# A change to a kernel

A Trainium2 kernel in raw Bass. Each change is traced through the code before it is run; then its result is given, and at the end why.

## The inputs

From the reference program:

~~~python
D_MODEL = 1024
BATCH = 1
SEQ = 512
DEPTH = 1
DEC_BATCH = 8
DEC_SEQ = 4
PAST_LEN = 4096
PAGE_SIZE = 128
N_META = 16
D_CONF = D_MODEL
CONF_K = 31
D_INNER = 2 * D_MODEL
SSM_HEAD_DIM = 64
SSM_HEADS = D_INNER // SSM_HEAD_DIM
SSM_GROUPS = 8
SSM_STATE = 128
SSM_K = 4
CONV_DIM = D_INNER + 2 * SSM_GROUPS * SSM_STATE
SSD_CHUNK = 128
SSM_NORM_GROUPS = SSM_GROUPS
N_GATES = 2
N_IN = 2 * D_CONF + D_INNER + CONV_DIM + SSM_HEADS + N_GATES * D_MODEL
N_EXPERT_GROUPS = 4
EXPERTS_PER_GROUP = 8
N_EXPERTS = N_EXPERT_GROUPS * EXPERTS_PER_GROUP
TOP_K_INNER = 2
D_EXPERT = D_MODEL // 4
EPS = 1e-6
kernel_name = "hybrid_conformer_ssd_hmoe_step"
~~~

The reference program's inputs, by name, type and shape:

~~~text
x_prompt: float32 [1, 512, 1024]
x_sample: float32 [8, 4, 1024]
state_conf_conv: float32 [1, 8, 30, 1024]
state_ssm_conv: float32 [1, 8, 3, 4096]
state_ssm: float32 [1, 8, 32, 64, 128]
meta_tokens: float32 [16, 1024]
norm_mix_w: float32 [1, 1024]
w_in: float32 [1, 1024, 10272]
conf_dw_w: float32 [1, 31, 1024]
conf_dw_b: float32 [1, 1024]
conf_ln_g: float32 [1, 1024]
conf_ln_b: float32 [1, 1024]
conf_out_w: float32 [1, 1024, 1024]
conf_out_b: float32 [1, 1024]
ssm_conv_w: float32 [1, 4, 4096]
ssm_conv_b: float32 [1, 4096]
dt_bias: float32 [1, 32]
a_log: float32 [1, 32]
d_skip: float32 [1, 32]
ssm_norm_w: float32 [1, 2048]
ssm_out_w: float32 [1, 2048, 1024]
gate_b: float32 [1, 2048]
w_o: float32 [1, 1024, 1024]
norm_ffn_w: float32 [1, 1024]
router_group_w: float32 [1, 1024, 4]
router_group_b: float32 [1, 4]
router_expert_w: float32 [1, 1024, 32]
router_expert_b: float32 [1, 32]
exp_w1: float32 [1, 32, 1024, 256]
exp_w3: float32 [1, 32, 1024, 256]
exp_w2: float32 [1, 32, 256, 1024]
norm_final_w: float32 [1024]
~~~

## The kernel

This version passes the check below. Parts that the changes do not touch are left out, as marked.

~~~python
from contextlib import ExitStack, contextmanager
import concourse.bass as bass
from concourse import mybir
F32 = mybir.dt.float32
F32R = mybir.dt.float32r
U32 = mybir.dt.uint32
ALU = mybir.AluOpType
ACT = mybir.ActivationFunctionType
AX_X = mybir.AxisListType.X
P = 128
D = 1024
KD = D // P
NSAMP, TSAMP = 8, 4
META, SEQ = 16, 512
SAMP = NSAMP * TSAMP
PROMPT = META + SEQ
T = SAMP + PROMPT
CK, SK = 31, 4
G = 8
# ... lines 20 to 23 left out
DI = 2 * D
# ... lines 25 to 29 left out
W_GV, W_GG, W_Z, W_X, W_B, W_C = 0, D, 2 * D, 4 * D, 6 * D, 7 * D
W_DT, W_GATE = 8 * D, 8 * D + NH
R_CW, R_CB, R_LG, R_LB, R_OB = 0, CK, CK + 1, CK + 2, CK + 3
R_NW = CK + 4
R_X, R_BC = CK + 6, CK + 16
# ... lines 35 to 37 left out
UO = 208
USPLIT = 512 - UO
# ... lines 40 to 43 left out
U_TILES = 10
BLOCKS = 10
U_OF = list(range(BLOCKS))
class Steps:
    def __init__(self, eng, sem):
        self.eng, self.sem, self.base, self.n = eng, sem, 0, 0
    def link(self, ins):
        ins.then_inc(self.sem, 1)
        self.n += 1
        self.eng.wait_ge(self.sem, self.base + self.n)
# ... lines 54 to 60 left out
def semaphores(nc):
    held = []
    def sem(name):
        held.append(nc.alloc_semaphore(name=name))
        return held[-1]
# ... lines 66 to 76 stand in the diff
    w_in = A["w_in"][0]
    with ExitStack() as ctx:
        def sb(name, shape, dt=F32):
            return ctx.enter_context(nc.sbuf_tensor(name, shape, dt))
        sem = ctx.enter_context(semaphores(nc))
        xh, xl = sb("xh", [P, KD, T], F32R), sb("xl", [P, KD, T], F32R)
        wh, wl = sb("wh", [P, RING, KD, P], F32R), sb("wl", [P, RING, KD, P], F32R)
        wdh, wdl = sb("wdh", [P, KD, NH], F32R), sb("wdl", [P, KD, NH], F32R)
        ring = sb("ring", [P, RING, KD, P])
        aout = sb("aout", [P, T])
        yout = sb("yout", [P, 2, T])
        eps = sb("eps", [P, 1])
        xin = keep["x1"][:, :, :]
        scr = xin.rearrange("p t d -> p (t d)")
        h0 = scr[:, 0:2048].rearrange("p (i b n) -> p i b n", i=2, b=NSAMP)
        h0T = scr[:, 2048:4096].rearrange("p (i b m) -> p i b m", i=2, b=NSAMP)
        Bblk = scr[0:SAMP, 4096:5120].rearrange("p (b n) -> p b n", b=NSAMP)
# ... lines 94 to 96 left out
        ssmrow = keep["wraw"][0:NSAMP * (SK - 1), :, :].rearrange("p a c -> p (a c)")
        wdt = stage[:, 3 * D:3 * D + KD * NH].rearrange("p (k m) -> p k m", k=KD)
        stC = sb("stC", [P, KD, NSAMP * (CK - 1)])
        stS = sb("stS", [P, 32, NSAMP * (SK - 1)])
# ... lines 101 to 105 left out
        Bm = sb("Bm", [SAMP, NSAMP])
# ... lines 107 to 121 left out
        th = sb("th", [P, 2, T])
        a_p = sb("a_p", [P, CK - 1 + PROMPT])
        a_s = sb("a_s", [P, NSAMP, CK - 1 + TSAMP])
        cacc = sb("cacc", [P, T])
        ybuf = sb("ybuf", [P, 2, T])
        zc = sb("zc", [P, 2, T])
        Ed = sb("Ed", [P, 2, T])
        ds0 = sb("ds0", [1, NH])
        dsrow = cv[0:1, :, :].rearrange("p q t -> p (q t)")[:, 0:DI]
# ... lines 131 to 139 left out
        xdt = sb("xdt", [P, 2, HG, HD])
        xtl = sb("xtl", [P, 2, HG, HD])
        hT = sb("hT", [P, HG, HD])
# ... lines 143 to 152 stand in the diff
        pS, pT, pC, pY = (ctx.enter_context(nc.psum_tensor(n, [P, 512], F32)) for n in ("pS", "pT", "pC", "pY"))
        turn = (pT, pS)
        s_xt = [sem(f"s_x{t}") for t in range(len(TILES))]
        s_nmix, s_crow, s_conf, s_ssm, s_wdt, s_dtb = map(
            sem, ("s_nmix", "s_crow", "s_conf", "s_ssm", "s_wdt", "s_dtb"))
        s_w = [sem(f"s_w{i}") for i in range(RING)]
        s_xh, s_xl, s_wdh, s_wdl, s_wh, s_wld, s_ast, s_yst, s_wraw = map(
            sem, ("s_xh", "s_xl", "s_wdh", "s_wdl", "s_wh", "s_wld", "s_ast", "s_yst", "s_wraw"))
        s_h0, s_early = sem("s_h0"), sem("s_early")
        s_st_conf, s_st_h, s_st_pk, s_st_pa, s_st_hp = map(
            sem, ("s_st_conf", "s_st_h", "s_st_pk", "s_st_pa", "s_st_hp"))
        s_zero, s_const, s_eps, s_sqrt, s_xs, s_fill, s_fillfree, s_cs = map(
            sem, ("s_zero", "s_const", "s_eps", "s_sqrt", "s_xs", "s_fill", "s_fillfree", "s_cs"))
        s_dtp, s_dtT, s_dtt, s_dte, s_dtl, s_a, s_tp, s_te, s_gd = map(
            sem, ("s_dtp", "s_dtT", "s_dtt", "s_dte", "s_dtl", "s_a", "s_tp", "s_te", "s_gd"))
        s_gc, s_u, s_ufree, s_raw, s_st, s_conv, s_thx, s_cv = map(
            sem, ("s_gc", "s_u", "s_ufree", "s_raw", "s_st", "s_conv", "s_thx", "s_cv"))
        s_cum, s_cumt, s_dect, s_decw, s_dec, s_gcb, s_R = map(
# ... lines 171 to 173 left out
        s_ga, s_cconv, s_z, s_yz, s_sq2, s_rec, s_yn = map(
            sem, ("s_ga", "s_cconv", "s_z", "s_yz", "s_sq2", "s_rec", "s_yn"))
        s_h0t, s_h0tev, s_Bblk, s_hs, s_hnew = map(sem, ("s_h0t", "s_h0tev", "s_Bblk", "s_hs", "s_hnew"))
        s_pk, s_out, s_outev = map(sem, ("s_pk", "s_out", "s_outev"))
        s_ident, s_expA, s_stc, s_sts, s_g, s_gst = map(
            sem, ("s_ident", "s_expA", "s_stc", "s_sts", "s_g", "s_gst"))
        s_cvs, s_ths, s_sum, s_root = map(sem, ("s_cvs", "s_ths", "s_sum", "s_root"))
        s_sqs, s_part = sem("s_sqs"), sem("s_part")
        s_csum, s_ds0, s_dsr, s_settled = sem("s_csum"), sem("s_ds0"), sem("s_dsr"), sem("s_settled")
        c_dve, c_act, c_pool = map(sem, ("c_dve", "c_act", "c_pool"))
        block = ctx.enter_context(nc.Block())
        def settled(eng):
            eng.sem_inc(s_settled, 1)
        def low_done(eng, g, k):
            eng.wait_ge(s_wld, BLOCKS * g + k + 1)
        def split_next(g, k):
            return (g, k + RING) if k + RING < BLOCKS else (g + 1, k + RING - BLOCKS)
        def multiplied(eng, g, k):
            eng.wait_ge(s_u, U_TILES * g + U_OF[k] + 2)
# ... lines 193 to 195 left out
        def _(sp):
            def w_block(g, k):
                first = [W_X + 2 * P * g, W_X + 2 * P * g + P, W_B + P * g, W_C + P * g, W_GV + P * g,
# ... lines 199 to 211 left out
            sp.dma_start(crow[0:CK, :], A["conf_dw_w"][0]).then_inc(s_crow, 16)
# ... lines 213 to 217 left out
            for i in range(2):
                dst = crow[R_X + 5 * i:R_X + 5 * i + 5, :].rearrange("r (g c) -> r g c", g=G)
                src = cw[:, 0:DI].rearrange("k (g i c) -> i k g c", i=2, g=G)[i]
                sp.dma_start(dst[0:SK], src).then_inc(s_crow, 16)
                src = cb[:, 0:DI].rearrange("k (g i c) -> i k g c", i=2, g=G)[i]
                sp.dma_start(dst[SK:SK + 1], src).then_inc(s_crow, 16)
                r = R_BC + 5 * i
                sp.dma_start(crow[r:r + SK, :], cw[:, DI + D * i:DI + D * i + D]).then_inc(s_crow, 16)
                sp.dma_start(crow[r + SK:r + SK + 1, :], cb[:, DI + D * i:DI + D * i + D]).then_inc(s_crow, 16)
                dst = crow[R_NW + i:R_NW + i + 1, :].rearrange("r (g c) -> r g c", g=G)
                src = A["ssm_norm_w"].rearrange("k (g i c) -> i k g c", i=2, g=G)[i]
                sp.dma_start(dst, src).then_inc(s_crow, 16)
# ... lines 230 to 236 left out
            def states_in(g):
                sp.wait_ge(s_xl, 2 * len(TILES))
                sp.wait_ge(s_st_h, 32 * g + 1)
                src = A["state_ssm"][0].rearrange("b (g i h) p n -> g i (h p) b n", i=2, h=2)
                for i in range(2):
                    sp.dma_start(h0[:, i], src[g, i]).then_inc(s_h0, 16)
            def decays_in(g):
                if isinstance(g, int) and g == 0:
                    sp.wait_ge(s_decw, 16)
                else:
                    sp.wait_ge(s_hnew, 4 * g + 1)
# ... lines 248 to 250 left out
                rows = keep["decay"][0].rearrange("(g h) t -> g (h t)", g=G)[g]
                sp.dma_start(stage[:, 0:HG * T], rows.partition_broadcast(P)).then_inc(s_dec, 16)
                for h in range(2):
                    for i in range(2):
# ... lines 255 to 282 stand in the diff
                settled(sp)
                sp.dma_start(keep["aconv"][g], aout[:, :]).then_inc(s_ast, 16)
            def blocks(g, ks):
# ... lines 286 to 289 left out
            def group(g, last=False):
                if isinstance(g, int) and g == 0:
                    blocks(g, range(RING, RING + 2))
                    sp.dma_start(O["new_conf_sample"][0][:, 0:CK - 1 - TSAMP, :],
                                 A["state_conf_conv"][0][:, TSAMP:CK - 1, :]).then_inc(s_st_conf, 16)
                    blocks(g, range(RING + 2, 8))
                    decays_in(g)
                else:
# ... lines 298 to 300 left out
                    results_out(g - 1)
# ... lines 302 to 304 left out
                if not isinstance(g, int) or g > 0:
# ... lines 306 to 312 left out
            for n in range(2):
                sp.dma_start(keep["wraw"][:, n, :].rearrange("p (k n) -> p k n", n=P),
                             A["ssm_out_w"][0].rearrange("(k p) n -> p k n", p=P)[:, :, P * n:P * n + P])\
                    .then_inc(s_wraw, 16)
            def early(n):
# ... lines 318 to 340 stand in the diff
            for started in (s_st_h, s_pe1, s_pe2, s_yn, s_u, s_g, s_cconv, s_conv, s_y, s_hs, s_T,
                            s_out, s_hnew, s_ufree, s_pk, s_xtl, s_W, s_L,
                            s_gst, s_st_pk, s_st_pa, s_st_hp, s_outev, s_ast, s_yst):
                pool.sem_inc(started, 1)
            k = Steps(pool, c_pool)
            for m in (U, SL, ones, Ub, SLb, Bm):
# ... lines 347 to 356 left out
            Ub3 = Ub[:, :].rearrange("k (b r) -> k b r", b=NSAMP)
            mask(Ub3, ALU.is_ge, 0, [[TSAMP, NSAMP], [1, TSAMP]], -1)
# ... lines 359 to 368 left out
            pool.memset(a_p[:, 0:CK - 1], 0.0).then_inc(s_const, 1)
            pool.wait_ge(s_cs, 1)
            with pool.Fori(0, G) as g:
# ... lines 372 to 378 left out
                for q, m in enumerate((2 * g, 2 * g + 1, G * 2 + g, G * 3 + g)):
                    pool.tensor_copy(raw_s[:, q, 0:SK - 1, :],
                                     stS[:, m, :].rearrange("p (b r) -> p r b", b=NSAMP)).then_inc(s_sts, 1)
# ... lines 382 to 385 left out
                pool.tensor_copy(gcum[:, :, :], cums[:, :, bass.ds(HG * g, HG)]).then_inc(s_gd, 1)
                pool.tensor_copy(gdt[:, :, :], dtt[:, :, bass.ds(HG * g, HG)]).then_inc(s_gd, 1)
# ... lines 388 to 392 left out
                pool.tensor_copy(a_s[:, :, 0:CK - 1],
                                 stC[:, g, :].rearrange("p (b r) -> p b r", b=NSAMP)).then_inc(s_stc, 1)
# ... lines 395 to 430 left out
        def u_cols(i, a, b):
            return pu[i % 2][:, UO + a:UO + b]
        @block.scalar
        def _(act):
# ... lines 435 to 441 left out
            def rms(t):
# ... lines 443 to 446 left out
                act.activation(ss[0:S, t:t + 1], ss[0:S, t:t + 1], ACT.Sqrt, scale=1.0 / D,
                               bias=eps[0:S, :]).then_inc(s_sqrt, 1)
# ... lines 449 to 513 left out
            def root(g):
                for r in range(2):
                    act.wait_ge(s_sum, 2 * g + r + 1)
                    act.activation(zc[:, 0, 280 * r:280 * r + 280], turn[r][:, 0:280], ACT.Ln,
                                   scale=1.0 / (2 * P), bias=eps[:, :]).then_inc(s_root, 1)
                act.wait_ge(s_root, 2 * g + 2)
                act.activation(zc[:, 1, :], zc[:, 0, :], ACT.Exp, scale=-0.5).then_inc(s_rec, 1)
            def group(g, is_first=False, is_last=False):
# ... lines 522 to 528 left out
                def raw(q):
# ... lines 530 to 541 left out
                    act.activation(cv[:, q, SAMP:T], u_cols(q, SAMP, T), ACT.Identity, scale=gc[:, r + SK - 1:r + SK],
                                   bias=gc[:, r + SK:r + SK + 1]).then_inc(s_raw, 1)
# ... lines 544 to 579 left out
                def decay(j):
                    ci = ORDER[j]
                    c, S = CHUNKS[ci]
                    L = Lx[:, j % 2]
# ... lines 584 to 587 left out
                    for h in range(HG):
                        last = act.activation(L[0:S, h, 0:S], cumB[0:S, h, c:c + S], ACT.Relu,
                                              bias=gcum[0:S, ci, h:h + 1], scale=-1.0)
                    last.then_inc(s_R, 1)
                    act.wait_ge(s_R, 6 * g + j + 1)
                    act.activation(L[0:S, :, 0:S], L[0:S, :, 0:S], ACT.Exp, scale=-1.0).then_inc(s_L, 1)
# ... lines 594 to 598 left out
                act.activation(zc[:, 1, :], u_cols(1, 0, T), ACT.Tanh, scale=0.5).then_inc(s_ufree, 1)
                def rows(j):
                    ci = ORDER[j]
                    S = CHUNKS[ci][1]
                    src, dst = turn[j % 2], Tt[:, j % 2]
# ... lines 604 to 609 left out
                    for h in range(HG):
                        act.activation(xdt[0:S, j % 2, h, :], src[0:S, HD * h:HD * h + HD], ACT.Copy,
                                       scale=gdt[0:S, ci, h:h + 1])
                    if S == P:
                        act.activation(dst.rearrange("s a t -> s (a t)"), src[:, 2 * P:4 * P], ACT.Copy).then_inc(s_T, 1)
                    else:
                        act.activation(dst[0:S, 0, :], src[0:S, 2 * P:3 * P], ACT.Copy)
                        act.activation(dst[0:S, 1, 0:S], src[0:S, 3 * P:3 * P + S], ACT.Copy).then_inc(s_T, 1)
                def z(i):
# ... lines 619 to 622 left out
                    act.activation(th[:, i, :], u_cols(i, 0, T), ACT.Tanh, scale=0.5).then_inc(s_z, 1)
                    act.activation(zc[:, i, :], u_cols(i, 0, T), ACT.Copy).then_inc(s_ufree, 1)
                def gate(i):
# ... lines 626 to 629 left out
                    act.activation(gbuf[:, :], u_cols(i, 0, T), ACT.Tanh, bias=gc[:, R_GB + i:R_GB + i + 1],
                                   scale=0.5).then_inc(s_g, 1)
                    act.wait_ge(s_g, 2 * g + i + 2)
                    act.sem_inc(s_ufree, 1)
                    act.dma_start(keep["gates"][i, g], gbuf[:, :]).then_inc(s_gst, 16)
                def h0_copy(r):
                    act.wait_ge(s_h0t, 4 * g + r + 1)
                    act.wait_ge(s_pe2, 6 * g + 1)
                    act.activation(h0T[:, r // 2, 4 * (r % 2):4 * (r % 2) + 4, :].rearrange("p b m -> p (b m)"),
                                   turn[r % 2][:, :], ACT.Copy).then_inc(s_h0tev, 1)
# ... lines 640 to 642 left out
                rows(0)
                rows(1)
                z(0)
                for j in (2, 3):
                    decay(j)
                    rows(j)
                z(1)
                for j in (4, 5):
                    decay(j)
                    rows(j)
# ... lines 653 to 657 left out
                act.activation(th[:, :, :], ybuf[:, :, :], ACT.Square).then_inc(s_sq2, 1)
                gate(1)
            group(0, is_first=True)
# ... lines 661 to 667 stand in the diff
        def _(pe):
            fill_no = [0]
            def fill(parts):
# ... lines 671 to 732 left out
            def states_added(g, r):
                pe.wait_ge(s_Bblk, g + 1)
                if r < 2:
                    pe.wait_ge(s_h0tev, 4 * g + r + 3)
                else:
                    pe.wait_ge(s_hnew, 4 * g + r)
                i, q = r // 2, r % 2
                pe.matmul(turn[r % 2][:, :], xtl[0:SAMP, 1, 2 * i:2 * i + 2, :],
                          Bblk[:, 4 * q:4 * q + 4, :], start=True, stop=True).then_inc(s_hs, 1)
            def closing(g):
                pe.wait_ge(s_y, 6 * g + 6 + 1)
                pe.wait_ge(s_pk, 7 * g + 7 + 1)
                for q in range(4):
                    last = pe.transpose(pC[0:27, P * q:P * q + P], pk[:, q, :], ident[:, :])
                last.then_inc(s_out, 1)
                for i in range(2):
                    pe.transpose(pY[:, P * i:P * i + P], hT[:, 2 * i:2 * i + 2, :].rearrange("n h p -> n (h p)"), ident[:, :])
# ... lines 750 to 759 stand in the diff
                U0 = U_TILES * g
                def free(r):
                    if r:
                        pe.wait_ge(s_ufree, U0 + r)
                    elif not is_first:
                        pe.wait_ge(s_ufree, U0)
                def block(k, first=0, end=KD):
                    r = U_OF[k]
                    if first == 0:
                        free(r)
                        low_done(pe, g, k)
                    for j in range(first, end):
                        for n, (w, x) in enumerate(((wh, xh), (wh, xl), (wl, xh))):
                            for a, b in ((0, USPLIT), (USPLIT, T)):
                                last = pe.matmul(u_cols(r, a, b), w[:, k % RING, j, :], x[:, j, a:b],
# ... lines 775 to 777 left out
                def stage1(j):
# ... lines 779 to 783 left out
                    if j < 2:
                        pe.wait_ge(s_hnew, 4 * g + 1)
                        if not is_first:
                            pe.wait_ge(s_root, 2 * g)
# ... lines 788 to 795 left out
                def stage2(j):
# ... lines 797 to 801 left out
                    pe.wait_ge(s_outev, 3 * g + 1)
# ... lines 803 to 814 left out
                def samples(r):
                    i, q = r // 2, r % 2
                    pe.wait_ge(s_h0tev, 4 * g + r + 1)
# ... lines 818 to 825 left out
                def states_turned(r):
# ... lines 827 to 830 left out
                    else:
                        pe.wait_ge(s_h0tev, 4 * g + r - 1)
# ... lines 833 to 897 left out
                block(9, 7)
                samples(3)
# ... lines 900 to 912 stand in the diff
            def stt(out, in0, scalar, in1, op0=ALU.mult, op1=ALU.add):
                return dve.scalar_tensor_tensor(out=out, in0=in0, scalar=scalar, in1=in1, op0=op0, op1=op1)
            dve.memset(eps[:, :], EPS).then_inc(s_eps, 1)
# ... lines 916 to 987 left out
            def conf_taps(g, js):
                for j in js:
# ... lines 990 to 995 left out
                    if j == 0:
                        bias = gc[:, R_CB:R_CB + 1]
# ... lines 998 to 1006 left out
            def states_new(g, rs):
                for r in rs:
                    dve.wait_ge(s_hs, 4 * g + r + 2)
                    dve.wait_ge(s_h0t, 4 * g + 4)
                    for b in range(4):
                        bb, i = 4 * (r % 2) + b, r // 2
                        last = stt(h0[:, i, bb, :], h0[:, i, bb, :],
                                   Ed[:, i, TSAMP * bb + TSAMP - 1:TSAMP * bb + TSAMP],
                                   turn[r % 2][:, P * b:P * b + P])
                    last.then_inc(s_hnew, 1)
            def squares_joined(g):
                dve.wait_ge(s_sq2, g + 1)
                dve.tensor_tensor(th[:, 0, :], th[:, 0, :], th[:, 1, :], ALU.add).then_inc(s_sqs, 1)
# ... lines 1020 to 1028 left out
            def scaled(g):
                dve.wait_ge(s_rec, g + 1)
                dve.wait_ge(s_yst, 16 * g + 1)
                for i in range(2):
                    stt(yout[:, i, :], ybuf[:, i, :], gc[:, R_NW + i:R_NW + i + 1], zc[:, 1, :],
                        ALU.mult, ALU.mult).then_inc(s_yn, 1)
            def group(g, is_first=False, is_last=False):
                def ssm_samples():
# ... lines 1037 to 1045 left out
                    bias = taps[:, :, SK].unsqueeze(2).unsqueeze(3).broadcast_to([P, 4, TSAMP, NSAMP])
# ... lines 1047 to 1068 left out
                def stage1(j):
# ... lines 1070 to 1072 left out
                    rows, L = Tt[:, j % 2], Lx[:, j % 2]
# ... lines 1074 to 1146 left out
                dve.wait_ge(s_ufree, U_TILES * g + 6 + 1)
                dve.wait_ge(s_stc, g + 1)
                dve.wait_ge(s_gcb, g + 1)
                dve.wait_ge(s_pk, 7 * g + 1)
                dve.wait_ge(s_cconv, g + 1)
                stt(a_s[:, :, CK - 1:], zc[:, 1, 0:SAMP].rearrange("p (b r) -> p b r", b=NSAMP), 1.0,
                    zc[:, 0, 0:SAMP].rearrange("p (b r) -> p b r", b=NSAMP), ALU.add, ALU.mult).then_inc(s_ga, 1)
                stt(a_p[:, CK - 1:], zc[:, 1, SAMP:T], 1.0, zc[:, 0, SAMP:T], ALU.add, ALU.mult).then_inc(s_ga, 1)
# ... lines 1155 to 1169 left out
                dve.wait_ge(s_ufree, U_TILES * g + 8 + 1)
                k.link(stt(zc[:, :, :], th[:, :, :], 1.0, zc[:, :, :], ALU.add, ALU.mult))
                taps(3)
                if not is_last:
                    split(g + 1, 0)
                taps(2)
# ... lines 1176 to 1181 stand in the diff
                    dve.tensor_scalar(cacc[:, 0:SAMP], csum[:, :], gc[:, R_CB:R_CB + 1], None, ALU.add).then_inc(s_part, 1)
                if not is_last:
                    split(g + 1, 1)
                assert next(ahead, None) is None
            group(0, is_first=True)
            with dve.Fori(0, G - 2) as g1:
                k.enter(g1, DVE_STEPS)
# ... lines 1189 to 1197 stand in the diff
NE, NGR, EPG, DE = 32, 4, 8, 256
SLOT = 128
PAIRS = 2 * (SAMP + SEQ)
# ... lines 1201 to 1205 left out
def mixer(nc, A, O, keep):
    cs, x1, ones = keep["cs"], keep["x1"], keep["ones"]
    with ExitStack() as ctx:
        def sb(name, shape, dt=F32):
            return ctx.enter_context(nc.sbuf_tensor(name, shape, dt))
        sem = ctx.enter_context(semaphores(nc))
        SSM, CONF, WO = KD, KD // 2, 4
        wraw = keep["wraw"]
        vh, vl = sb("vh", [P, 2, 2 * D], F32R), sb("vl", [P, 2, 2 * D], F32R)
        yh, yl = sb("yh", [P, 2 * KD, T], F32R), sb("yl", [P, 2 * KD, T], F32R)
        ah, al, mh, ml = yh[:, 0:KD, :], yl[:, 0:KD, :], yh[:, KD:, :], yl[:, KD:, :]
        YR = 3
        yraw = sb("yraw", [P, YR, 2, T])
# ... lines 1219 to 1225 stand in the diff
        gated = mg[:, KD - 1, 0:CK - 1 + PROMPT]
        ss2 = sb("ss2", [P, 8])
        pm = [ctx.enter_context(nc.psum_tensor(f"pm{i}", [P, 1024], F32)) for i in range(2)]
# ... lines 1229 to 1231 left out
        s_yr = [sem(f"m_yr{i}") for i in range(YR)]
        s_g = [sem(f"m_g{i}") for i in range(4)]
        s_xr, s_p, s_stat, s_mean, s_cen, s_sq, s_inv, s_root, s_tan, s_act, s_ya, s_gfree, s_mg, s_o, \
# ... lines 1235 to 1241 stand in the diff
        c_dve = sem("m_dve")
        block = ctx.enter_context(nc.Block())
        def cols(ps, a, b):
            return ps[:, UO + a:UO + b]
        def y_rows(n):
            return early_rows(x1, n) if n < EARLY else yraw[:, n % YR]
        def yr_count(n):
            return 16 * ((n - EARLY) // YR + 1)
# ... lines 1250 to 1256 left out
        def slot_done(eng, m):
            if m < SSM:
                eng.wait_ge(s_p, m + 1)
            elif m < SSM + CONF:
                eng.wait_ge(s_p, SSM + 2 * (m - SSM) + 2)
            elif m == SSM + CONF:
                eng.wait_ge(s_wo, 1)
            else:
                eng.wait_ge(s_o, NT)
        @block.sync
        def _(sp):
            def weights(m):
# ... lines 1269 to 1278 left out
                dst = wraw[:, m % 2, :].rearrange("p (k n) -> p k n", k=src.shape[1])
                sp.dma_start(dst, src).then_inc(s_w[m % 2], 16)
            for n in range(EARLY, KD):
                if n >= EARLY + YR:
                    sp.wait_ge(s_yl, n - YR + 1)
# ... lines 1284 to 1299 stand in the diff
                    pool.wait_ge(s_gfree, n - 3)
                pool.dma_start(gt[:, n % 4, :], keep["gates"][1 - n // KD, n % KD]).then_inc(s_g[n % 4], 16)
        @block.tensor
        def _(pe):
            def sum_block(ps, j, rhs):
                for a, b in ((0, USPLIT), (USPLIT, T)):
                    last = pe.matmul(cols(ps, a, b), ones[:, :], rhs[:, a:b], start=(j == 0), stop=(j == KD - 1))
                return last
            def product(r, m, w_cols, hi, lo, K, split_sem, per):
# ... lines 1309 to 1314 left out
                for j in range(K):
                    if m == 0 and j % 4 == 0:
                        if j < 12:
                            pe.wait_ge(s_vl0, j // 4 + 1)
# ... lines 1319 to 1327 left out
            for n in range(SSM):
                product(n, n, lambda j: slice(P * j, P * j + P), yh, yl, 2 * KD, s_yl, 2)
                if n == 1:
                    pe.wait_ge(s_ac, 32)
                    pe.wait_ge(s_taps, 1)
# ... lines 1333 to 1335 left out
                if n == 2:
                    for j in range(KD):
                        pe.wait_ge(s_sq, j + 1)
                        sum_block(po, j, sq[:, j % 2, :]).then_inc(s_sqf, 1)
# ... lines 1340 to 1361 left out
        def _(act):
            def high(m):
# ... lines 1364 to 1366 left out
                act.activation(vh[:, m % 2, :], wraw[:, m % 2, :], ACT.Copy).then_inc(s_vh, 1)
            for n in range(KD):
                if n % 2 == 0:
                    act.activation(vh[:, 0, quarter(n // 2)], wraw[:, 0, quarter(n // 2)],
                                   ACT.Copy).then_inc(s_vh0 if n < KD - 2 else s_vh, 1)
                if n >= EARLY:
# ... lines 1373 to 1376 left out
            high(3)
            act.wait_ge(s_stat, 1)
# ... lines 1379 to 1384 stand in the diff
            high(4)
            act.wait_ge(s_inv, 1)
            act.activation(rs[:, :], rr[:, :], ACT.Sqrt).then_inc(s_root, 1)
            for j in range(KD):
# ... lines 1389 to 1391 left out
                act.activation(sq[:, j % 2, :], aconv[:, j, :], ACT.Tanh, scale=0.5).then_inc(s_tan, 1)
                if j % 2 == 1:
                    high(5 + j // 2)
            for j in range(KD):
                act.wait_ge(s_act, j + 1)
                act.wait_ge(s_p, SSM)
                act.activation(ah[:, j, :], aconv[:, j, :], ACT.Copy).then_inc(s_ah, 1)
# ... lines 1399 to 1402 left out
            for n in range(KD):
# ... lines 1404 to 1406 left out
                act.activation(ya[:, n % 2, :], cols(pm[n % 2], 0, T), ACT.Identity, scale=0.5,
                               bias=cs[:, n, R_OB:R_OB + 1]).then_inc(s_ya, 1)
# ... lines 1409 to 1424 left out
        def _(dve):
# ... lines 1426 to 1430 left out
            def low(m):
                dve.wait_ge(s_vh, m + 1)
                rest(vl[:, m % 2, :], wraw[:, m % 2, :], vh[:, m % 2, :]).then_inc(s_vl, 1)
# ... lines 1434 to 1438 left out
            for n in range(KD):
                if n % 2 == 0:
                    if n < KD - 2:
                        dve.wait_ge(s_vh0, n // 2 + 1)
                    else:
                        dve.wait_ge(s_vh, 1)
                    q = quarter(n // 2)
                    rest(vl[:, 0, q], wraw[:, 0, q], vh[:, 0, q]).then_inc(s_vl0 if n < KD - 2 else s_vl, 1)
                dve.wait_ge(s_yh, n + 1)
                if n == 1:
                    dve.wait_ge(keep["s_ylast"], 16)
                rest(yl[:, 2 * n:2 * n + 2, :], y_rows(n), yh[:, 2 * n:2 * n + 2, :]).then_inc(s_yl, 1)
            low(1)
            dve.wait_ge(s_ac, 32)
            for j in range(CK - TRAIL, CK):
                acc = aconv[:, KD - 1, SAMP:T]
                ins = stt(acc, gated[:, j:j + PROMPT], cs[:, KD - 1, R_CW + j:R_CW + j + 1], acc)
                if j == CK - 1:
                    ins.then_inc(s_taps, 1)
# ... lines 1458 to 1463 left out
            for j in range(KD):
                dve.tensor_tensor(aconv[:, j, :], aconv[:, j, :], mean[:, :], ALU.subtract).then_inc(s_cen, 1)
# ... lines 1466 to 1470 left out
            dve.wait_ge(s_root, 1)
# ... lines 1472 to 1485 left out
            for j in range(KD):
                dve.wait_ge(s_ah, j + 1)
                rest(al[:, j, :], aconv[:, j, :], ah[:, j, :]).then_inc(s_al, 1)
# ... lines 1489 to 1562 left out
def route(nc, A, O, keep):
    x1, ident, ones, place, wgt = (keep[n] for n in ("x1", "ident", "ones", "pos", "wgt"))
    with ExitStack() as ctx:
        def sb(name, shape, dt=F32):
            return ctx.enter_context(nc.sbuf_tensor(name, shape, dt))
        sem = ctx.enter_context(semaphores(nc))
# ... lines 1569 to 1788 left out
            k.link(dve.tensor_copy(keep["first"][:, :], fst[0:1, :]))
# ... lines 1790 to 1792 left out
            dve.tensor_copy(keep["rows"][:, :], late[:, :]).then_inc(s_done, 1)
# ... lines 1794 to 1802 left out
def experts(nc, A, O, keep):
    ident = keep["ident"]
    with ExitStack() as ctx:
        def sb(name, shape, dt=F32):
            return ctx.enter_context(nc.sbuf_tensor(name, shape, dt))
        sem = ctx.enter_context(semaphores(nc))
# ... lines 1809 to 1820 left out
        py = ctx.enter_context(nc.psum_tensor("ey", [P, 1024], F32))
        s_xg = [sem(f"e_xg{t}") for t in range(NSORT)]
        s_turn, s_even, s_odd = sem("e_turn"), sem("e_even"), sem("e_odd")
        s_yst = [sem(f"e_yst{b}") for b in range(2)]
# ... lines 1825 to 1829 left out
        after = xc[:, :, :].rearrange("p k c -> p (k c)")
# ... lines 1831 to 1835 left out
        s_nf, s_x2, s_sum, s_var, s_sd, s_out, s_st = map(sem, ("f_nf", "f_x2", "f_sum", "f_var", "f_sd", "f_out", "f_st"))
# ... lines 1837 to 1861 left out
        def is_last(i):
# ... lines 1863 to 1866 left out
        def _(sp):
# ... lines 1868 to 1901 left out
            for n, t in enumerate(LAST):
                S = OT[t][1]
                sp.wait_ge(s_out, n + 1)
                dst = (O["y_sample"].rearrange("b t d -> (b t) d") if t == 0
# ... lines 1906 to 1978 left out
        def _(act):
# ... lines 1980 to 1987 left out
            def rows(i, b, c):
# ... lines 1989 to 2038 left out
        def _(dve):
# ... lines 2040 to 2049 left out
            def rows(i, b, c):
# ... lines 2051 to 2096 left out
            def variance(n):
                t = LAST[n]
                S = OT[t][1]
                dve.wait_ge(s_sum, n + 1)
# ... lines 2101 to 2118 left out
_OUTS = [("y_prompt", (1, SEQ, D)), ("y_sample", (NSAMP, TSAMP, D)), ("new_conf_prompt", (1, 1, CK - 1, D)),
         ("new_sconv_prompt", (1, 1, SK - 1, 4 * D)), ("new_ssm_prompt", (1, 1, NH, HD, N)),
         ("new_conf_sample", (1, NSAMP, CK - 1, D)), ("new_sconv_sample", (1, NSAMP, SK - 1, 4 * D)),
         ("new_ssm_sample", (1, NSAMP, NH, HD, N))]
def program(nc, A, O):
    with ExitStack() as ctx:
        def sb(name, shape, dt=F32):
            return ctx.enter_context(nc.sbuf_tensor(name, shape, dt))
        keep = {"gates": nc.dram_tensor("gates", (2, KD, P, T), F32, kind="Internal").ap(),
                "aconv": nc.dram_tensor("conv_rows", (KD, P, T), F32, kind="Internal").ap(),
                "gated": nc.dram_tensor("gated_rows", (P, CK - 1 + PROMPT), F32, kind="Internal").ap(),
                "yrows": nc.dram_tensor("ssd_rows", (G, 2, P, T), F32, kind="Internal").ap(),
                "decay": nc.dram_tensor("decay_rows", (2, NH, T), F32, kind="Internal").ap(),
                "xs": nc.dram_tensor("xs_rows", (PAIRS, D), F32, kind="Internal").ap(),
                "x1_rows": nc.dram_tensor("x1_rows", (SAMP + SEQ, D), F32, kind="Internal").ap(),
                "ysc": nc.dram_tensor("pair_rows", (PAIRS, D), F32, kind="Internal").ap()}
        keep["ident"], keep["ones"], keep["rstd"] = sb("ident", [P, P]), sb("ones", [P, P]), sb("rstd", [P, 8])
        keep["nwe"] = sb("nwe", [P, KD])
        keep["pos"], keep["wgt"] = sb("pos", [P, 2 * NT], U32), sb("wgt", [P, 2, NT])
        keep["expert"], keep["first"] = sb("expert", [1, OVER], U32), sb("first", [1, NTILE], U32)
        keep["rows"] = sb("rows", [P, NTILE], U32)
# ... lines 2140 to 2148 stand in the diff
                keep.update(expert_room(nc, room, last, keep["x1"]))
                route(nc, A, O, keep)
                experts(nc, A, O, keep)
def kernel(**inputs):
# ... lines 2153 to 2157 left out
    arrays, A, O = {}, {}, {}
    for name, value in inputs.items():
        a = _np.ascontiguousarray(value)
        arrays[f"in_{name}"] = a
        A[name] = nc.dram_tensor(f"in_{name}", a.shape, _mybir.dt.float32, kind="ExternalInput").ap()
    for name, shape in _OUTS:
        O[name] = nc.dram_tensor(f"out_{name}", shape, _mybir.dt.float32, kind="ExternalOutput").ap()
    program(nc, A, O)
    r = _run(nc, [arrays], core_ids=[0])
    return tuple(r.results[0][f"out_{name}"] for name, _ in _OUTS)
~~~

## The check

Each version is built for the chip and then run in the instruction-level simulator with its race detector on. The run must end, and the outputs must be finite and agree with the reference within bounds. A version can fail by a data race, a semaphore race, a deadlock, NaN or inf, wrong values, a read of memory that it has not written, or a refusal by the build. The simulator fills memory that was never written with NaN and refuses most reads of bytes that still belong to an earlier tile. The race detector takes semaphore waits and drains, with what follows from them, as order. Queue order serves between TensorE's matmuls and transposes, except in the row-tile case below; on another engine it does not order a compute instruction's write after an earlier compute instruction's read, whatever the distance. It also counts as data races, when nothing orders them, two engines on one PSUM bank and 32-partition quadrant, reads included; two matmuls from different row tiles of one tiling mode into one bank and quadrant; and two Pool instructions in which different Q7 cores both read or both write the same 16 partitions, the cores being counted from each operand's start partition. A wait on an engine's compute instruction covers its earlier compute instructions. Most reads of SBUF or PSUM bytes last written under another tensor's name are refused, padding included.

## Change 1, to the kernel above

~~~diff
--- before.py
+++ after.py
@@ -66,11 +66,31 @@
     yield sem
     nc.clear_and_free_semaphores(held)
     nc.all_engine_barrier()
-EARLY = 3
+EARLY = 2
 def early_rows(x1, n):
     flat = x1[:, :, :].rearrange("p t d -> p (t d)")
-    first = (2 * D, 2 * D + 2 * T, 0)[n]
+    first = 2 * D + 2 * T * n
     return flat[:, first:first + 2 * T].rearrange("p (i t) -> p i t", i=2)
+def result_rows(seam):
+    flat = seam[:, :, :].rearrange("p i t -> p (i t)")
+    return (flat[0:27, 0:4 * P].rearrange("r (q c) -> r q c", q=4), flat[0:62, 4 * P:5 * P],
+            flat[:, 5 * P:7 * P].rearrange("p (i n) -> p i n", i=2))
+def result_stores(eng, O, g, rows, s_pk, s_pa, s_hp):
+    pks, pa_rows, hout = rows
+    for dst, r0, n in ((O["new_sconv_prompt"][0, 0], 0, 3),
+                       (O["new_sconv_sample"][0].rearrange("b r c -> (b r) c"), 3, 24)):
+        eng.dma_start(dst[:, bass.ds(2 * P * g, 2 * P)].rearrange("r (q c) -> r q c", q=2),
+                      pks[r0:r0 + n, 0:2, :]).then_inc(s_pk, 16)
+        for q in range(2):
+            eng.dma_start(dst[:, bass.ds(DI + D * q + P * g, P)],
+                          pks[r0:r0 + n, 2 + q, :]).then_inc(s_pk, 16)
+    eng.dma_start(O["new_conf_prompt"][0, 0][:, bass.ds(P * g, P)],
+                  pa_rows[0:CK - 1, :]).then_inc(s_pa, 16)
+    eng.dma_start(O["new_ssm_prompt"][0, 0].rearrange("(g i h) p n -> g (h p) i n", i=2, h=2)[g],
+                  hout[:, :, :]).then_inc(s_hp, 16)
+    for r in range(TSAMP):
+        eng.dma_start(O["new_conf_sample"][0][:, CK - 1 - TSAMP + r, bass.ds(P * g, P)],
+                      pa_rows[CK - 1 + NSAMP * r:CK - 1 + NSAMP * r + NSAMP, :]).then_inc(s_pa, 16)
 def trunk(nc, A, O, keep):
     cs = keep["cs"]
     ident, ones = keep["ident"], keep["ones"]
@@ -143,10 +163,8 @@
         hTd = sb("hTd", [P, HG, HD])
         yi = sb("yi", [P, 2, P])
         pk = sb("pk", [P, 4, 27])
-        pk_rows = sb("pk_rows", [27, 4, P])
+        pk_rows, pa_rows, hout = result_rows(keep["seam"])
         pa = sb("pa", [P, 62])
-        pa_rows = sb("pa_rows", [62, P])
-        hout = sb("hout", [P, 2, P])
         nmix = th[:, :, :].rearrange("p i t -> p (i t)")[:, 0:D]
         dtT = decT[:, 0, :]
         pu = [ctx.enter_context(nc.psum_tensor(f"pu{i}", [P, 1024], F32)) for i in range(2)]
@@ -255,28 +273,17 @@
                         rows = keep["decay"][1].rearrange("(g i h) t -> g i h t", g=G, i=2)[g, i, h]
                         sp.dma_start(Ed[HD * h:HD * h + HD, i, :], rows.partition_broadcast(HD)).then_inc(s_dec, 16)
             def results_out(g):
+                samples_out(g, s_st_h)
+                sp.wait_ge(s_outev, 3 * g + 3 + 1)
+                result_stores(sp, O, g, (pk_rows, pa_rows, hout), s_st_pk, s_st_pa, s_st_hp)
+                rows_out(g, s_yst)
+            def samples_out(g, stored):
                 sp.wait_ge(s_hnew, 4 * g + 4 + 1)
                 dst = O["new_ssm_sample"][0].rearrange("b (g i h) p n -> g i (h p) b n", i=2, h=2)
                 for i in range(2):
-                    sp.dma_start(dst[g, i], h0[:, i]).then_inc(s_st_h, 16)
-                sp.wait_ge(s_outev, 3 * g + 3 + 1)
-                pks = pk_rows[:, :, :]
-                for dst, r0, n in ((O["new_sconv_prompt"][0, 0], 0, 3),
-                                   (O["new_sconv_sample"][0].rearrange("b r c -> (b r) c"), 3, 24)):
-                    sp.dma_start(dst[:, bass.ds(2 * P * g, 2 * P)].rearrange("r (q c) -> r q c", q=2),
-                                 pks[r0:r0 + n, 0:2, :]).then_inc(s_st_pk, 16)
-                    for q in range(2):
-                        sp.dma_start(dst[:, bass.ds(DI + D * q + P * g, P)],
-                                     pks[r0:r0 + n, 2 + q, :]).then_inc(s_st_pk, 16)
-                sp.dma_start(O["new_conf_prompt"][0, 0][:, bass.ds(P * g, P)],
-                             pa_rows[0:CK - 1, :]).then_inc(s_st_pa, 16)
-                sp.dma_start(O["new_ssm_prompt"][0, 0].rearrange("(g i h) p n -> g (h p) i n", i=2, h=2)[g],
-                             hout[:, :, :]).then_inc(s_st_hp, 16)
-                for r in range(TSAMP):
-                    sp.dma_start(O["new_conf_sample"][0][:, CK - 1 - TSAMP + r, bass.ds(P * g, P)],
-                                 pa_rows[CK - 1 + NSAMP * r:CK - 1 + NSAMP * r + NSAMP, :]).then_inc(s_st_pa, 16)
+                    sp.dma_start(dst[g, i], h0[:, i]).then_inc(stored, 16)
+            def rows_out(g, stored):
                 sp.wait_ge(s_yn, 2 * g + 2 + 1)
-                stored = keep["s_ylast"] if isinstance(g, int) and g == G - 1 else s_yst
                 sp.dma_start(keep["yrows"][g].rearrange("i p t -> p i t"), yout[:, :, :]).then_inc(stored, 16)
             def conv_out(g):
                 sp.wait_ge(s_cconv, g + 1 + 1)
@@ -318,23 +325,21 @@
                 sp.dma_start(early_rows(keep["x1"], n), keep["yrows"][n].rearrange("i p t -> p i t")).then_inc(s_early, 16)
             sp.wait_ge(s_hs, 4 * G + 1)
             sp.wait_ge(s_yst, 16 * (G - 1) + 1)
-            sp.wait_ge(s_part, 1)
-            sp.dma_start(keep["aconv"][G - 1], cacc[:, :]).then_inc(s_part, 16)
-            sp.dma_start(keep["gated"][:, :], a_p[:, :]).then_inc(s_part, 16)
             early(0)
             early(1)
-            results_out(G - 1)
-            sp.wait_ge(s_st_h, 32 * G + 1)
-            early(2)
-            sp.wait_ge(s_part, 33)
+            samples_out(G - 1, keep["s_hlast"])
+            rows_out(G - 1, keep["s_ylast"])
+            sp.wait_ge(s_part, 1)
+            sp.dma_start(keep["aconv"][G - 1], cacc[:, :]).then_inc(keep["s_parts"], 16)
+            sp.dma_start(keep["gated"][:, :], a_p[:, :]).then_inc(keep["s_parts"], 16)
             sp.wait_ge(s_early, 16 * EARLY)
             sp.wait_ge(s_wraw, 32)
-            sp.wait_ge(s_st_h, 32 * G + 1)
+            sp.wait_ge(s_st_h, 32 * (G - 1) + 1)
             sp.wait_ge(s_ast, 16 * (G - 1) + 1)
             sp.wait_ge(s_yst, 16 * (G - 1) + 1)
-            sp.wait_ge(s_st_pk, 96 * G + 1)
-            sp.wait_ge(s_st_pa, 80 * G + 1)
-            sp.wait_ge(s_st_hp, 16 * G + 1)
+            sp.wait_ge(s_st_pk, 96 * (G - 1) + 1)
+            sp.wait_ge(s_st_pa, 80 * (G - 1) + 1)
+            sp.wait_ge(s_st_hp, 16 * (G - 1) + 1)
             sp.wait_ge(s_st_conf, 16)
         @block.gpsimd
         def _(pool):
@@ -661,7 +666,10 @@
             with act.Fori(0, G - 2) as g1:
                 group(g1 + 1)
             group(G - 1, is_last=True)
-            root(G - 1)
+            act.wait_ge(s_sum, 2 * (G - 1) + 1)
+            act.activation(zc[:, 0, :], u_cols(0, 0, T), ACT.Ln, scale=1.0 / (2 * P), bias=eps[:, :]).then_inc(s_root, 1)
+            act.wait_ge(s_root, 2 * (G - 1) + 1)
+            act.activation(zc[:, 1, :], zc[:, 0, :], ACT.Exp, scale=-0.5).then_inc(s_rec, 1)
             rows_moved(G - 1)
             act.wait_ge(s_gst, 32 * G + 1)
         @block.tensor
@@ -750,10 +758,7 @@
                 pe.transpose(pY[0:62, 2 * P:3 * P], pa[:, :], ident[:, :]).then_inc(s_out, 1)
             def squares_summed(g, r):
                 pe.wait_ge(s_sqs, g + 1)
-                if not (isinstance(g, int) and g == G - 1):
-                    pe.wait_ge(s_hnew, 4 * g + 4 + r)
-                else:
-                    pe.wait_ge(s_h0tev, 4 * g + 3 + r)
+                pe.wait_ge(s_hnew, 4 * g + 4 + r)
                 pe.matmul(turn[r][:, 0:280], ones[:, :], th[:, 0, 280 * r:280 * r + 280],
                           start=True, stop=True).then_inc(s_sum, 1)
             def group(g, is_first=False):
@@ -900,13 +905,16 @@
             group(0, is_first=True)
             with pe.Fori(0, G - 1) as g1:
                 group(g1 + 1)
-            for r in range(2):
-                squares_summed(G - 1, r)
-            for r in range(4):
-                if r < 2:
-                    pe.wait_ge(s_root, 2 * (G - 1) + r + 1)
-                states_added(G - 1, r)
+            states_added(G - 1, 0)
+            states_added(G - 1, 1)
             closing(G - 1)
+            pe.wait_ge(s_ufree, U_TILES * (G - 1) + 9 + 1)
+            pe.wait_ge(s_sqs, G)
+            for a, b in ((0, USPLIT), (USPLIT, T)):
+                last = pe.matmul(u_cols(0, a, b), ones[:, :], th[:, 0, a:b], start=True, stop=True)
+            last.then_inc(s_sum, 1)
+            states_added(G - 1, 2)
+            states_added(G - 1, 3)
         @block.vector
         def _(dve):
             k = Steps(dve, c_dve)
@@ -1176,6 +1184,11 @@
                 stage2(5)
                 dve.wait_ge(s_y, 6 * g + 6 + 1)
                 stt(ybuf[:, :, :], ybuf[:, :, :], 0.5, zc[:, :, :], ALU.mult, ALU.mult).then_inc(s_yz, 1)
+                if is_last:
+                    states_new(g, range(2))
+                    squares_joined(g)
+                    states_new(g, range(2, 4))
+                    scaled(g)
                 taps(3)
                 if is_last:
                     conf_samples(g)
@@ -1189,9 +1202,6 @@
                 group(g1 + 1)
                 k.leave(G - 2)
             group(G - 1, is_last=True)
-            squares_joined(G - 1)
-            states_new(G - 1, range(4))
-            scaled(G - 1)
 OT = [(0, SAMP)] + CHUNKS[2:]
 NT = len(OT)
 ROW = [0] + [SAMP + P * t for t in range(NT - 1)]
@@ -1219,7 +1229,7 @@
         aconv = sb("aconv", [P, KD, T])
         mg = sb("mg", [P, KD, T])
         gt = sb("gt", [P, 4, T])
-        sq = sb("sq", [P, 2, T])
+        sq = keep["seam"]
         rs = sb("rs", [P, T])
         rr = sb("rr", [P, T])
         mean, ya = rr, sq
@@ -1235,7 +1245,7 @@
             s_x1, s_ssq, s_var, s_sd = map(sem, (
                 "m_xr", "m_p", "m_stat", "m_mean", "m_cen", "m_sq", "m_inv", "m_root",
                 "m_tan", "m_act", "m_ya", "m_gfree", "m_mg", "m_o", "m_x1", "m_ssq", "m_var", "m_sd"))
-        s_vh0, s_vl0, s_taps = sem("m_vh0"), sem("m_vl0"), sem("m_taps")
+        s_vh0, s_vl0, s_taps, s_res = map(sem, ("m_vh0", "m_vl0", "m_taps", "m_res"))
         s_lin, s_rinv, s_sqf, s_ss, s_ac, s_wo = map(sem, ("m_lin", "m_rinv", "m_sqf", "m_ss", "m_ac", "m_wo"))
         s_vh, s_vl, s_yh, s_yl, s_ah, s_al, s_mh, s_ml = map(
             sem, ("m_vh", "m_vl", "m_yh", "m_yl", "m_ah", "m_al", "m_mh", "m_ml"))
@@ -1284,16 +1294,19 @@
                 if n == KD - 1:
                     sp.wait_ge(keep["s_ylast"], 16)
                 sp.dma_start(yraw[:, n % YR], keep["yrows"][n].rearrange("i p t -> p i t")).then_inc(s_yr[n % YR], 16)
+            sp.wait_ge(keep["s_parts"], 32)
             sp.dma_start(aconv[:, :, :], keep["aconv"].rearrange("k p t -> p k t")).then_inc(s_ac, 16)
             sp.dma_start(gated, keep["gated"]).then_inc(s_ac, 16)
             for m in range(2, SSM + CONF + WO):
                 weights(m)
                 if m == SSM:
+                    sp.wait_ge(keep["s_hlast"], 32)
                     sp.dma_start(x1[0:SAMP, 0, :], A["x_sample"].rearrange("b t d -> (b t) d")).then_inc(s_xr, 16)
                     sp.dma_start(x1[:, 1:NT, :],
                                  A["x_prompt"][0].rearrange("(t p) d -> p t d", p=P)).then_inc(s_xr, 16)
         @block.gpsimd
         def _(pool):
+            result_stores(pool, O, G - 1, result_rows(keep["seam"]), s_res, s_res, s_res)
             pool.wait_ge(s_yr[(KD - 1) % YR], yr_count(KD - 1))
             for n in range(2 * KD):
                 if n >= 4:
@@ -1379,6 +1392,8 @@
             act.activation(mean[:, :], cols(pst, 0, T), ACT.Copy, scale=1.0 / D).then_inc(s_mean, 1)
             for j in range(KD):
                 act.wait_ge(s_cen, j + 1)
+                if j == 0:
+                    act.wait_ge(s_res, 16 * 12)
                 if j >= 2:
                     act.wait_ge(s_sqf, j - 1)
                 act.activation(sq[:, j % 2, :], aconv[:, j, :], ACT.Square).then_inc(s_sq, 1)
@@ -2140,9 +2155,10 @@
         with ExitStack() as outer:
             keep["x1"] = outer.enter_context(nc.sbuf_tensor("x1", [P, NT, D], F32))
             last = outer.enter_context(semaphores(nc))
-            keep["s_ylast"] = last("s_ylast")
+            keep["s_ylast"], keep["s_hlast"], keep["s_parts"] = map(last, ("s_ylast", "s_hlast", "s_parts"))
             with nc.sbuf_tensor("cs", [P, KD, NR], F32) as keep["cs"], \
-                    nc.sbuf_tensor("wraw", [P, 2, 2 * D], F32) as keep["wraw"]:
+                    nc.sbuf_tensor("wraw", [P, 2, 2 * D], F32) as keep["wraw"], \
+                    nc.sbuf_tensor("seam", [P, 2, T], F32) as keep["seam"]:
                 trunk(nc, A, O, keep)
                 mixer(nc, A, O, keep)
             with ExitStack() as room:
~~~

### Trace

1. The hunks, in order:
- `EARLY` goes from 3 to 2, and `early_rows` becomes linear. `result_rows` and `result_stores` are new helpers.
- `pk_rows`, `pa_rows` and `hout` become views of `keep["seam"]`.
- `results_out` is split into `samples_out`, `result_stores` and `rows_out`.
- SP tail: the last h0, yout, cacc and a_p stores signal `s_hlast`, `s_ylast` and `s_parts`. The final waits fall to G-1 counts.
- ACT tail: one Ln over `u_cols(0, 0, T)`.
- PE: `squares_summed` loses its last-group branch, and the tail is reordered with the sum in pu0.
- DVE: `states_new`, `squares_joined` and `scaled` move inside the last group.
- Mixer: `sq` is `seam`, `s_res` is new, SP waits on `s_parts` and `s_hlast`, and Pool issues the last result stores.
- `program`: two outer semaphores and `seam` [128, 2, 560].

2. Early rows. n=0 covers elements 2048 to 3168 of x1 and n=1 covers 3168 to 4288, the same ranges as before. They cross h0T (2048 to 4096) and the first part of Bblk (4096 to 5120). Could Bblk still be read? `sp.wait_ge(s_hs, 4 * G + 1)` counts the start value 1 and four `states_added` per group, so all readers are done. Neither range touches h0 at 0 to 2048, so the h0 stores may stay in flight. `16 * EARLY` is 32 for two loads.

3. Yraw counts. n=2..7 use slots 2,0,1,2,0,1. `yr_count(2)`=16, `yr_count(5)`=32 and `yr_count(7)`=16*(5//3+1)=32, the second load of slot 1. Slot reuse at n=5 waits for `s_yl` 3, after n=2. yrows[2] landed before `s_yst` reached 16*(G-1)+1. This holds.

4. Seam views. pk_rows takes columns 0:512, pa_rows 512:640 and hout 640:896 of 1120. They are disjoint and in bounds. The writers in the trunk and the Pool stores use the name seam. Per group the stores are 2*3 for pk, 5 for pa and 1 for hp, so 12. That matches 96, 80 and 16 in the trunk, and `act.wait_ge(s_res, 16 * 12)` demands the full total before the first write of `sq`. Later writes of `sq` and its alias `ya` follow that wait.

5. Does Pool read seam before ACT's last `rows_moved(G - 1)` finishes? SP no longer waits on `s_outev` for G-1. Between the two stand the end of the Block and `nc.all_engine_barrier()` in `semaphores`. The check takes drains as order, but the builder code of the Block's end is not printed. This edge is left to the barrier alone.

6. Last h0 stores. `samples_out` waits for `s_hnew` 4G+1, all four `states_new`. The mixer rewrites x1 only after `sp.wait_ge(keep["s_hlast"], 32)`, both DMAs in full. `s_st_h` gets 32*(G-1) from groups 0..6 plus 1, which is the new final wait. The pk, pa and hp waits match in the same way.

7. cacc and a_p now leave the trunk in flight. DRAM side: the mixer loads aconv and gated after `s_parts` 32, both DMAs complete. SBUF side: which mixer tensor lies over cacc and a_p? Mixer offsets from the common base are vh and vl to 32768, yh to 68608, yl to 104448, yraw to 117888, aconv to 135808, mg to 153728 and gt to 162688. The aconv and gated loads are behind `s_parts`, but yraw and gt loads are not. `x1` 20480, wraw 16384, seam 4480, cs about 1.9 KiB and ident and ones 1 KiB put the base near 44 KB. The Trainium skill gives about 208 KiB usable, so the trunk's own span is at most about 168 KB. After cacc come ybuf, zc, Ed, ds0, xdt, xtl, hT, hTd, yi, pk and pa, about 21 KB, plus lines 131 to 139. Thus cacc and a_p end below 148 KB, under gt at 153728.

8. Could they reach down into yraw or yl? Before th stand, among others, xh, xl, wh, wl, ring, aout, yout, stC, stS, then the left-out lines with cv and the raw buffers. The `n == 1` guard on `s_ylast` fits RING=3, with yout at 76992 to 81472 and stS ending at 92256 or later. Cv (8960) and raw_p (about 8.5 KB) alone could bring th near 110 KB, and gc, dtt and the masks add more. The exact place depends on left-out lines. The printed lines show no overlap, so this stays a risk and not a finding.

9. yout: `rows_out` waits `s_yn` 2G+1 and signals `s_ylast`. The DVE wait at n=1 and the SP wait at n=KD-1 still stand. Seam shifts both stages alike, so relative places hold. The mixer exchanges a 4480-byte sq for seam, and the trunk grows by 4480-3584=896 bytes. This growth is small.

10. PE tail, g=7. `states_added(0)` waits `s_h0tev` 4g+3 and r=1 waits 4g+4, the ACT copies that last read pT and pS. `closing` waits `s_y` and `s_pk`. The sum into pu0 waits `s_ufree` 10g+10. With start value 1, tile 8, the last on pu0, releases at 10g+10. Outputs are columns 208:512 and 512:768, one bank each. Tile 9 sits in pu1.

11. Is there a cycle? DVE `states_new(0,1)` needs `s_hs` 4g+2 and 4g+3, from the first two PE calls. `squares_joined` needs `s_sq2`, which ACT gives after `s_yz`, issued just before on DVE. `states_new(2,3)` needs PE past `closing` and the sum. `closing` needs `s_pk` 7g+8; DVE itself waits for `s_pk` 7g+1 before refilling a_s and a_p, so those copies read buffers filled earlier in the group and not the remaining taps. The sum needs `s_sqs` G, given before `states_new(2)`. `states_added(2)` waits `s_hnew` 4g+2 and r=3 waits 4g+3, both given by the first two. `split(g+1, ...)` is absent in the last group, and block 9 does not depend on the moved code. No cycle appears.

12. Root. `s_sum` reaches 2(G-1)+1 with one increment, ACT's Ln follows, `s_root` gives the same count, then Exp gives `s_rec` G. zc[:, 0] was read by the DVE product before `s_sqs`, which leads through PE to ACT, so the write is ordered. `scaled` needs `s_yst` 16(G-1)+1 from group 6, independent of the later taps. Ln scale 1/(2P) over the same ones-sum gives the same value.

13. Does `closing` lose order it had from the squares and later `states_added`? Its operands are pk, pa and hT, and its banks pC and pY. `s_y` 6g+7 is also what DVE waits for after `stage2(5)`, and it covers earlier DVE instructions. The hT write lies in left-out lines, and nothing printed puts it after that increment.

14. Weighing: every count closes, and no cycle, illegal operand or unwritten read is found. The riskiest access is the mixer's early writes over cacc and a_p in flight. The aconv region closes by `sp.wait_ge(keep["s_parts"], 32)`, while the exact address rests on left-out allocations. Next is Pool's read of seam across the barrier. The forecast is a pass, and if it fails, a data race is the likeliest form.

Verdict before the run: it passes the check (chance of passing: 77 in 100).

### Result

The version failed with a data race.

~~~text
RaceCondition: Single-core race (core 0)
WRITE(yl) without proper synchronization with prior op READ(yout) that updates s_ylast to 16, but this WRITE only waited on s_ylast >= 0. The prior op is SDMA packets on HWDGE queue of SP (qSPDynamicHW) engines 0,1,2,3,4,5,6,7,8,9,10,11,12,13,14,15 (#280 on engine 0).
Prior Instruction I-429 :  SP DMACopy wait:S[s_yn]>=17 out=[dt.float32@ssd_rows_set+1003520:[[560, 128], [71680, 2], [1, 560]]] in=[dt.float32@yout_set:[[1120, 128], [560, 2], [1, 560]]] queue=qSPDynamicHW mode=Copy oob_is_err=True cce_op=AluOpType.bypass single_packet=False ant_dge_precooked=True  update:S[s_ylast]+=16
Current Instruction I-6081 : DVE TensorTensor wait:S[m_yh]>=1 out=[dt.float32r@yl_set:[[8960, 128], [1, 1120]]] in=[dt.float32@x1_set+2048:[[5120, 128], [1, 1120]], dt.float32@yh_set:[[8960, 128], [1, 1120]]] op=AluOpType.subtract  update:S[m_yl]++1
~~~

## Trying a fix

The read is SP's store of `yout` in `rows_out(G - 1, keep["s_ylast"])`. The write, with input `x1_set+2048`, is DVE's `rest` at n=0 into `yl[:, 0:2, :]`; its `s_ylast` wait comes only at n=1. Before the change, `early(2)` followed the store on SP's queue over the same rings; its write came after that read, and `s_early` was awaited. Now both early loads precede the store. `yl` starts at 68608 past the common base. RING is left out; likely it is 2, which puts `yout` at 64704 to 69184, across slice 0, not at step 9's 76992. The repair puts the full 16 before slice 0, so the DVE wait moves to n=0. Slices from n=2 depend on later SP loads, and yrows[7] already waits for `s_ylast`.

~~~diff
--- before.py
+++ after.py
@@ -1461,5 +1461,5 @@
                     rest(vl[:, 0, q], wraw[:, 0, q], vh[:, 0, q]).then_inc(s_vl0 if n < KD - 2 else s_vl, 1)
                 dve.wait_ge(s_yh, n + 1)
-                if n == 1:
+                if n == 0:
                     dve.wait_ge(keep["s_ylast"], 16)
                 rest(yl[:, 2 * n:2 * n + 2, :], y_rows(n), yh[:, 2 * n:2 * n + 2, :]).then_inc(s_yl, 1)
~~~

DVE now sees all 16 increments before its first write of `yl`, and queue position keeps n=1 behind the same wait. The store was issued in the trunk and needs nothing from the mixer, so no cycle arises; no count or allocation changes. The remaining risk is a second race that this one hid: `cacc` and `a_p` in flight under a mixer tensor, or Pool's stores from `seam`. Later SP loads on the same rings cover much of the first, so a pass is likelier. Chance of passing: 77 in 100.

The patched version passed the check.

The run confirms that DVE's wait at n=0 closes the race and that no second one shows in the check; the patched version was not run on a chip. The patch cures the fault and gives up the overlap of DVE's n=0 write of `yl` with the last `yout` store. `RING` = 2 stays an inference about a left-out line. The figure in "step 9's 76992" stands in step 8.

## Why change 1 failed

A buffer that a DMA still reads may be overwritten only behind the full count of its semaphore or behind something ordered after its reads. The Trainium skill's DMA page gives the first rule.

Before the change the second form held. Within one ring a later packet's write comes after an earlier packet's read. `early(2)`, issued after the `yout` store, has the same 128 partitions outermost, so it runs on the same 16 engines, and `sp.wait_ge(s_early, 16 * EARLY)` demanded all 48. The `n == 1` guard protected nothing at n=0, nor does it meet `yout` at n=1 if `RING` is 2.

A chip could be harmed too: by the same page only the full semaphore count shows the DMA done, so `yrows[7]` could take `yl` data (not run).

The trace in hindsight. Step 9 stopped short: "The DVE wait at n=1 and the SP wait at n=KD-1 still stand." Both stood, but neither covers n=0. Step 8 had taken RING=3 because the `n == 1` guard then fits `yout` at 76992 to 81472. The size was thus inferred from the guard it should have tested. It was false: slice 0 of `yl` ends at 73088, below 76992, so with 3 the reported write could not meet `yout`. The printed code points to 2: at the end of a group DVE prepares only `split(g + 1, 0)` and `split(g + 1, 1)`, while `split_next` returns `k + RING - BLOCKS` for the next group. With 2, the `KD - 1` guard fits too, since `yout` then reaches the n=7 rows of `yh`.

Step 2 counted `16 * EARLY` as 32 but never asked what the removed `early(2)` had ordered. The addresses of stS and th in step 8 rest on the same ring size and, with 2, count 12288 bytes too much for wh, wl and ring. Step 14 ranked cacc and a_p first; the `s_parts` lines are unchanged in the patched version, which passed.

To carry over. When a change removes or reorders a DMA whose wait came after another store on the same queue, check whether that wait was the store's only cover, and place the store's source buffer against the next stage's first writes with sizes not inferred from the guards.
